# A change to a kernel

A Trainium2 kernel in Tile. Each change is traced through the code before it is run; then its result is given, and at the end why.

## The inputs

From the reference program:

~~~python
D_MODEL = 1024
BATCH = 1
SEQ = 512
DEPTH = 2
GRID_W = 64
CTX_LEN = 256
EPS = 1e-6
N_BRANCH = 4
BRANCH_W = D_MODEL // 2
CHUNK = GRID_W
CONV_W = 4
CONV_LEFT = 2
RG_W = BRANCH_W
RG_BLOCKS = 8
RG_BW = RG_W // RG_BLOCKS
RG_C = 8.0
GLA_H = 4
GLA_DK = BRANCH_W // (2 * GLA_H)
GLA_DV = BRANCH_W // GLA_H
GLA_RANK = 16
GLA_GATE_NORM = 16.0
HG_H = 4
HG_DK = 128
HG_DV = BRANCH_W // HG_H
ML_H = 4
ML_DK = BRANCH_W // ML_H
ML_DV = BRANCH_W // ML_H
N_GROUPS = 4
EXPERTS_PER_GROUP = 4
N_EXPERTS = N_GROUPS * EXPERTS_PER_GROUP
TOP_K = 2
D_EXPERT = D_MODEL // 2
MOE_BLOCK = 128
IN_WIDTH = sum(w for _, w in IN_PARTS)
kernel_name = 'hybrid_bidir_recurrent_hmoe_dit'
~~~

The reference program's inputs, by name, type and shape:

~~~text
x: float32 [1, 512, 1024]
c: float32 [1, 1024]
ctx: float32 [1, 256, 1024]
c_ctx: float32 [1024]
ada_w: float32 [2, 1024, 6144]
ada_b: float32 [2, 6144]
norm_mix_g: float32 [2, 1024]
norm_ffn_g: float32 [2, 1024]
w_in: float32 [2, 1024, 7216]
rg_conv_w: float32 [2, 4, 512]
rg_conv_b: float32 [2, 512]
rg_gate_w: float32 [2, 2, 2, 8, 64, 64]
rg_gate_b: float32 [2, 2, 2, 512]
rg_lambda: float32 [2, 2, 512]
gla_w_lr: float32 [2, 2, 16, 256]
gla_b_lr: float32 [2, 2, 256]
gla_norm_g: float32 [2, 128]
hgrn_lb_logits: float32 [2, 2, 512]
hgrn_norm_g: float32 [2, 128]
ml_conv_w: float32 [2, 4, 1024]
ml_conv_b: float32 [2, 1024]
ml_gate_b: float32 [2, 2, 2, 4]
ml_norm_g: float32 [2, 128]
w_branch: float32 [2, 4, 512, 1024]
w_merge: float32 [2, 1024, 4096]
b_merge: float32 [2, 4096]
w_out: float32 [2, 1024, 1024]
moe_w_group: float32 [2, 1024, 4]
moe_b_group: float32 [2, 4]
moe_w_expert: float32 [2, 1024, 16]
moe_b_expert: float32 [2, 16]
moe_w1: float32 [2, 16, 1024, 512]
moe_w3: float32 [2, 16, 1024, 512]
moe_w2: float32 [2, 16, 512, 1024]
final_norm_g: float32 [1024]
~~~

## The kernel

This version passes the check below. Parts that the changes do not touch are left out, as marked.

~~~python
from contextlib import ExitStack
import concourse.bass as bass
import concourse.tile as tile
from concourse import mybir
F32 = mybir.dt.float32
R32 = mybir.dt.float32r
BF16 = mybir.dt.bfloat16
I32 = mybir.dt.int32
AF = mybir.ActivationFunctionType
A = mybir.AluOpType
AX = mybir.AxisListType
PSUM = bass.MemoryType.PSUM
DRAM = bass.MemoryType.DRAM
ET = mybir.EngineType
D = 1024
KD = 8
NCTX = 256
NLAT = 512
TOK = NCTX + NLAT
NCH = TOK // 128
EPS = 1e-6
NE = 16
DE = 512
TW = 784
WT = 1024
OFF = {}
_o = 0
for _n, _w in (("rg_x", 512), ("rg_y", 512), ("gla_q", 256), ("gla_k", 256), ("gla_v", 512),
               ("gla_g", 512), ("gla_lr", 32), ("hg_q", 512), ("hg_i", 512), ("hg_f", 1024),
               ("hg_g", 512), ("ml_q", 512), ("ml_k", 512), ("ml_v", 512), ("ml_o", 512),
               ("ml_if", 16)):
    OFF[_n] = _o
    _o += _w
PACK = (("norm_mix_g", 8), ("rg_conv_w", 16), ("rg_conv_b", 4), ("rg_gate_b", 16), ("rg_lambda", 8),
        ("gla_b_lr", 4), ("gla_norm_g", 1), ("hgrn_norm_g", 1), ("ml_norm_g", 1), ("ml_conv_w", 32),
        ("ml_conv_b", 8), ("norm_ffn_g", 8))
PIN = (14, 0)
SLOTS = ((9, 10, 11, 0, 1, 2, 3, 4, 5, 6, 7, 8), (9, 10, 11, 6, 7, 8, 0, 1, 2, 3, 4, 5))
DPOS = 7
LA = (2, 1)
FILL = ((2, 4, 0, 0, 0, 0, 0), (2, 0, 0, 0, 0, 0, 0))
EU = ((0, 1, 1, 1), (1, 2, 2, 0))
ASPL = (0, 3)
class Carve:
    def __init__(self, k):
        self.k, self.cur, self.off = k, None, TW
    def tile(self, shape, dt=F32, name="", tag=None, bufs=1):
        n = 1
        for d in shape[1:]:
            n *= d
        w = n if dt != BF16 else (n + 1) // 2
        if self.off + w > TW:
            self.cur, self.off = self.k.t(), 0
        v = self.cur[: shape[0], self.off : self.off + w]
        self.off += w
        if dt != F32:
            v = v.bitcast(dt)[:, :n]
        if len(shape) == 3:
            v = v.rearrange("p (a b) -> p a b", b=shape[2])
        elif len(shape) == 4:
            v = v.rearrange("p (a b c) -> p a b c", b=shape[2], c=shape[3])
        return v
class Kern:
    def __init__(self, tc, ctx, ins, out):
        self.tc = tc
        self.nc = tc.nc
        self.ins = ins
        self.out = out
        self.ctx = ctx
        nc = self.nc
        self.V, self.S, self.G, self.T = nc.vector, nc.scalar, nc.gpsimd, nc.tensor
        self.cst = ctx.enter_context(tc.tile_pool(name="cst", bufs=1))
        self.wp = ctx.enter_context(tc.tile_pool(name="wp", bufs=1))
        self.dr = ctx.enter_context(tc.tile_pool(name="dr", bufs=1, space=DRAM))
        self.ps = ctx.enter_context(tc.tile_pool(name="ps", bufs=1, space=PSUM))
        self.n = 0
    def nm(self, s):
        self.n += 1
        return f"{s}{self.n}"
    def psum(self, tag):
        bufs = {"mm": 4, "sc": 2, "oo": 2}[tag]
        return self.ps.tile([128, 512], F32, name=self.nm(tag), tag=tag, bufs=bufs)
    def ct(self, shape, dt=F32, name="c"):
        return self.cst.tile(shape, dt, name=self.nm(name))
    def t(self, dt=F32):
        return self.mx.tile([128, TW], dt, name=self.nm("t"), tag="t", bufs=self.t_bufs)
    def tt(self):
        return self.t()[:, :TOK]
    def b24(self, dt=F32):
        return self.bp.tile([128, 8 * TOK], dt, name=self.nm("b"), tag="b24", bufs=3)
    def act(self, out, in_, func, scale=1.0, bias=0.0):
        if isinstance(bias, float) and bias not in (0.0, 1.0):
            bias = self.bias_col(bias)[: out.shape[0]]
        return self.S.activation(out, in_, func, bias=bias, scale=scale)
    def bias_col(self, v):
        if v not in self.bcols:
            c = self.ct([128, 1], name="bc")
            self.G.memset(c, v)
            self.bcols[v] = c
        return self.bcols[v]
    def consts(self):
        G, V = self.G, self.V
        self.bcols = {}
        self.ident = self.ct([128, 128], name="id")
        G.memset(self.ident, 1.0)
        G.affine_select(self.ident, self.ident, [[1, 128]], A.is_equal, 0.0, base=0, channel_multiplier=-1)
        ji = self.ct([128, 128], I32, name="ji")
        jj = self.ct([128, 128], I32, name="jj")
        G.iota(ji, [[1, 128]], base=0, channel_multiplier=0)
        G.iota(jj, [[0, 128]], base=0, channel_multiplier=1)
        V.tensor_tensor(ji, ji, jj, A.bitwise_xor)
        tmp = jj.bitcast(F32)
        self.lvl = {}
        for b in (8, 16, 32, 64):
            m = self.ct([128, 128], name="lv")
            V.tensor_scalar(m, ji, float(b), None, A.is_ge)
            V.tensor_scalar(tmp, ji, float(2 * b), None, A.is_lt)
            V.tensor_tensor(m, m, tmp, A.mult)
            self.lvl[b] = m.bitcast(I32)
        self.dgm = {}
        for b in (8, 16):
            for d in (0, 1):
                m = self.ct([128, 128], name="dg")
                V.tensor_scalar(m, ji, float(b), None, A.is_lt)
                s = 1 if d == 0 else -1
                G.affine_select(m, m, [[s, 128]], A.is_ge, 0.0, base=0, channel_multiplier=-s)
                self.dgm[b, d] = m
        self.big = []
        for d in (0, 1):
            m = self.ct([128, 128], name="bg")
            G.memset(m, 0.0)
            s = 1 if d == 0 else -1
            G.affine_select(m, m, [[s, 128]], A.is_ge, 1e30, base=0, channel_multiplier=-s)
            self.big.append(m)
        self.mk = self.ct([128, TOK + 1], name="mk")
        G.memset(self.mk, 1.0)
        G.memset(self.mk[:, 0 : TOK : 128], 0.0)
        G.memset(self.mk[:, TOK : TOK + 1], 0.0)
        self.seld = []
        for d in (0, 1):
            m = self.ct([8, 1], name="sd")
            G.memset(m, 1.0)
            s = -1 if d == 0 else 1
            G.affine_select(m, m, [[0, 1]], A.is_ge, 0.0, base=3 if d == 0 else -4, channel_multiplier=s)
            self.seld.append(m)
    def params(self, l):
        ins, G, V, T = self.ins, self.G, self.V, self.T
        rows = self.ct([128, 128], name="prow")
        P = {}
        r = 0
        for name, n in PACK:
            src = ins[name][l]
            if name in ("rg_gate_b",):
                src = src.rearrange("a b (t q) -> (a b t) q", q=128)
            elif len(src.shape) == 2:
                src = src.rearrange("a (t q) -> (a t) q", q=128)
            else:
                src = src.rearrange("(t q) -> t q", q=128)
            G.dma_start(rows[r : r + n, :], src)
            P[name] = (r, n)
            r += n
        if l == 1:
            for dd in (0, 1):
                G.dma_start(rows[r : r + 8, :], ins["hgrn_lb_logits"][dd].rearrange("a (t q) -> (a t) q", q=128))
                P["lb", dd] = (r, 8)
                r += 8
        cols = self.ct([128, 128 + 32], name="pcol")
        pt = self.psum("mm")
        T.transpose(pt[:, :r], rows[:r, :], self.ident[:r, :r])
        V.tensor_copy(cols[:, :r], pt[:, :r])
        rb = (self.mt() if l else self.wt())[:32, :128]
        G.dma_start(rb, ins["b_merge"][l].rearrange("(t q) -> t q", q=128))
        pt2 = self.psum("mm")
        T.transpose(pt2[:, :32], rb, self.ident[:32, :32])
        V.tensor_scalar(cols[:, 128:160], pt2[:, :32], 0.5, None, A.mult)
        P = {k: cols[:, a : a + n] for k, (a, n) in P.items()}
        P["hb_merge"] = cols[:, 128:160]
        return P
    def params2(self, l, P):
        ins, G, V = self.ins, self.G, self.V
        x = self.ct([128, 64], name="pext")
        P["hgate_b"] = x[:, 0:16]
        V.tensor_scalar(x[:, 0:16], P["rg_gate_b"], 0.5, None, A.mult)
        lam = P["rg_lambda"]
        w = self.ct([128, 5, 8], name="plam")
        V.tensor_scalar(w[:, 0], lam, -1.0, 0.0, A.mult, A.max)
        V.tensor_scalar(w[:, 1], lam, -1.0, None, A.mult)
        V.tensor_tensor(w[:, 1], w[:, 1], lam, A.min)
        self.act(w[:, 1], w[:, 1], AF.Exp)
        V.tensor_scalar(w[:, 2], w[:, 1], 2.0, None, A.add)
        V.reciprocal(w[:, 2], w[:, 2])
        V.tensor_tensor(w[:, 1], w[:, 1], w[:, 2], A.mult)
        V.tensor_tensor(w[:, 2], w[:, 1], w[:, 1], A.mult)
        V.memset(w[:, 3], 1.0 / 17.0)
        for c in (15, 13, 11, 9, 7, 5, 3, 1):
            V.tensor_tensor(w[:, 3], w[:, 3], w[:, 2], A.mult)
            V.tensor_scalar(w[:, 3], w[:, 3], 1.0 / c, None, A.add)
        V.tensor_tensor(w[:, 3], w[:, 3], w[:, 1], A.mult)
        V.scalar_tensor_tensor(w[:, 4], w[:, 3], 2.0, w[:, 0], A.mult, A.add)
        P["p4sp"] = x[:, 16:24]
        V.tensor_scalar(x[:, 16:24], w[:, 4], 4.0, None, A.mult)
        P["m4sp"] = x[:, 24:32]
        V.tensor_scalar(x[:, 24:32], w[:, 4], -4.0, None, A.mult)
        P["ngla_b"] = x[:, 32:36]
        V.tensor_scalar(x[:, 32:36], P["gla_b_lr"], -1.0, None, A.mult)
        for i, k in enumerate(("gla_norm_g", "hgrn_norm_g", "ml_norm_g")):
            P["h" + k] = x[:, 36 + i : 37 + i]
            V.tensor_scalar(P["h" + k], P[k], 0.5, None, A.mult)
        if l == 1:
            z = x[:, 40:48]
            V.tensor_tensor(z, P["lb", 1], P["lb", 0], A.subtract)
            self.act(z, z, AF.Exp)
            V.tensor_scalar(z, z, 1.0, None, A.add)
            V.reciprocal(z, z)
            P["hk"] = x[:, 48:56]
            V.tensor_scalar(x[:, 48:56], z, 0.5, None, A.mult)
            P["nhk"] = x[:, 56:64]
            V.tensor_scalar(x[:, 56:64], z, -0.5, None, A.mult)
        dq = self.nc.sync if l else G
        mg = self.ct([8, 4], name="mlg")
        gb = ins["ml_gate_b"][l]
        with self.nc.allow_non_contiguous_dma(reason="sixteen gate biases"):
            for d in (0, 1):
                dq.dma_start(mg[4 * d : 4 * d + 4, 0:1], gb[d, 0].unsqueeze(1))
                dq.dma_start(mg[4 * d : 4 * d + 4, 1:2], gb[d, 1].unsqueeze(1))
        G.tensor_scalar(mg[:, 2:3], mg[:, 1:2], -1.0, None, A.mult)
        P["mlg"] = mg
        mb = self.ct([128, 20], name="moeb")
        dq.dma_start(mb[:, 0:4], ins["moe_b_group"][l].unsqueeze(0).to_broadcast([128, 4]))
        dq.dma_start(mb[:, 4:20], ins["moe_b_expert"][l].unsqueeze(0).to_broadcast([128, 16]))
        P["moeb"] = mb
    def rsqrt(self, pool, x, n, scale):
        V = self.V
        w = pool.tile([128, 3, 24], F32, name=self.nm("rs"), tag="rs", bufs=3)
        a, y, z = w[:, 0, :n], w[:, 1, :n], w[:, 2, :n]
        V.tensor_scalar(a, x, scale, EPS, A.mult, A.add)
        V.tensor_scalar(y.bitcast(I32), a.bitcast(I32), 1, None, A.logical_shift_right)
        V.tensor_scalar(y.bitcast(I32), y.bitcast(I32), -1.0, float(0x5F3759DF), A.mult, A.add)
        for _ in range(3):
            V.scalar_tensor_tensor(z, y, -0.5, y, A.mult, A.mult)
            V.tensor_tensor(z, z, a, A.mult)
            V.scalar_tensor_tensor(y, z, 1.5, y, A.add, A.mult)
        return y
    def wt(self, dt=F32):
        return self.wp.tile([128, WT], dt, name=self.nm("w"), tag="w", bufs=9)
    def split(self, raw, eng=None, tile=None):
        n = raw.shape[1]
        tile = tile or (lambda: self.wt(R32))
        h = tile()[:, :n]
        lo = tile()[:, :n]
        self.S.copy(h, raw)
        (eng or self.V).tensor_tensor(lo, raw, h.bitcast(F32), A.subtract)
        return h, lo
    def wload(self, src, kt, nc_, eng=None):
        raw = self.wt()[:, : kt * nc_]
        (eng or self.nc.sync).dma_start(raw.rearrange("p (k n) -> p k n", n=nc_), src.rearrange("(k p) n -> p k n", p=128))
        h, lo = self.split(raw)
        return h.rearrange("p (k n) -> p k n", n=nc_), lo.rearrange("p (k n) -> p k n", n=nc_)
    def chunks(self, l):
        return ((0, 256), (256, 512)) if l == 0 else ((256, 512),)
    def proj(self, w, toks, kt=KD, x=None, M=128, c0=0):
        wh, wl = w
        xh, xl = x or self.u
        outs = [self.psum("mm")[:M, :n] for _, n in toks]
        for k in range(kt):
            for i, (a, b) in enumerate(((wh, xh), (wh, xl), (wl, xh))):
                for o, (t0, n) in zip(outs, toks):
                    self.T.matmul(o, a[:, k, c0 : c0 + M], b[:, k, t0 : t0 + n],
                                  start=(k == 0 and i == 0), stop=(k == kt - 1 and i == 2))
        return outs
    ALL = ((0, 256), (256, 512))
    def win(self, l, col, n=128):
        return self.ins["w_in"][l][:, col : col + n]
# ... lines 274 to 286 left out
    def evac(self, dst, outs, toks, func=AF.Copy, scale=1.0, bias=0.0, t0=0):
        for o, (a, n) in zip(outs, toks):
            self.act(dst[:, a - t0 : a - t0 + n], o, func, scale=scale, bias=bias)
    def ada_init(self, pool):
        T, V = self.T, self.V
        rows = pool.tile([24, 128], F32, name="crow")
# ... lines 293 to 297 left out
        s = pool.tile([128, 16], F32, name="cs")
        th = pool.tile([128, 16], F32, name="cth")
        ng = pool.tile([128, KD], F32, name="ng")
# ... lines 301 to 306 left out
        z = pool.tile([128, KD, 34], F32, name="ccz")
# ... lines 308 to 315 left out
        self.mod = [self.dr.tile([2, 6 * D], F32, name=f"mod{l}") for l in (0, 1)]
    def ada(self, n, P, split=None):
        for l, g in self.jobs[:n]:
            b = self.wp.tile([2, 512], F32, name=self.nm("ab"), tag="ab", bufs=3)
            self.G.dma_start(b, self.ins["ada_b"][l][g * 512 : g * 512 + 512].unsqueeze(0).to_broadcast([2, 512]))
            self.ada_mm(l, g, b, *((split, range(8), 1) if split else (self.wt, ())))
            self.ada_flush()
            self.pend = (l, P[l], g, b)
        del self.jobs[:n]
    def ada_flush(self):
        if self.pend:
            self.ada_tail(*self.pend)
        self.pend = None
    def ada_mm(self, l, g, b, tile, parts, kw=2):
        T, V = self.T, self.V
# ... lines 331 to 347 left out
    def ada_tail(self, l, P, g, b):
# ... lines 349 to 362 left out
        if part == 4:
            gr = self.wp.tile([2, 512], F32, name=self.nm("ab"), tag="ab", bufs=3)
# ... lines 365 to 368 left out
    def modrow(self, dst, l, part, which):
        self.nc.sync.dma_start(dst, self.mod[l][which, part * D : part * D + D].unsqueeze(0).to_broadcast([128, D]))
    def norm_mix(self, l, pool, hget):
        V, S, G, T = self.V, self.S, self.G, self.T
        AB = self.AB[l]
        uh = self.b24(R32).rearrange("p (k t) -> p k t", t=TOK)
        ul = self.b24(R32).rearrange("p (k t) -> p k t", t=TOK)
        st = pool.tile([128, NCH], F32, name=self.nm("ss"), tag="ss", bufs=1)
        for c in range(0, NCH, 2):
            w = 1 if c < 2 else 0
            hs = []
            for j in (c, c + 1):
                h = hget(j)
                junk = pool.tile([128, D], BF16, name=self.nm("jk"), tag="jk", bufs=1)
                S.activation(junk, h, AF.Square, accum_out=st[:, j : j + 1])
                hs.append(h)
            rs = self.rsqrt(pool, st[:, c : c + 2], 2, 1.0 / D)
            for j in (0, 1):
                if j:
                    S.activation(hs[j], hs[j], AF.Copy, scale=rs[:, j : j + 1])
                else:
                    V.tensor_scalar(hs[j], hs[j], rs[:, j : j + 1], None, A.mult)
            ts = slice(c * 128, c * 128 + 256)
            for a in range(0, KD, 2):
                pt = self.psum("mm")
                for i in (0, 1):
                    for j in (0, 1):
                        T.transpose(pt[:, i * 256 + j * 128 : i * 256 + j * 128 + 128], hs[j][:, (a + i) * 128 : (a + i + 1) * 128], self.ident)
                u = self.mt()
                for i in (0, 1):
                    k = a + i
                    s = slice(i * 256, i * 256 + 256)
                    if i:
                        V.tensor_scalar(u[:, s], pt[:, s], AB[:, w, 0, k : k + 1], AB[:, w, 1, k : k + 1], A.mult, A.add)
                    else:
                        self.act(u[:, s], pt[:, s], AF.Identity, scale=AB[:, w, 0, k : k + 1], bias=AB[:, w, 1, k : k + 1])
                uv = u.rearrange("p (k t) -> p k t", t=256)
                S.copy(uh[:, a : a + 2, ts], uv)
                (V if a % 4 else G).tensor_tensor(ul[:, a : a + 2, ts], uv, uh[:, a : a + 2, ts].bitcast(F32), A.subtract)
        self.u = (uh, ul)
    def first_norm(self, pool, X, c, xt=None):
        V, S, T = self.V, self.S, self.T
        if xt is None:
            xt = pool.tile([128, KD, TOK], F32, name="xt")
        st = pool.tile([128, 2], F32, name=self.nm("ss"), tag="ss", bufs=2)
        for j in (c, c + 1):
            self.nc.sync.dma_start(X[:, j], self.ins["ctx"][0][j * 128 : j * 128 + 128] if j < 2 else self.ins["x"][0][(j - 2) * 128 : (j - 1) * 128])
        for j in (0, 1):
            junk = pool.tile([128, D], BF16, name=self.nm("jk"), tag="jk", bufs=1)
# ... lines 418 to 433 left out
    def first_mod(self, xt, k0):
        V, S, G = self.V, self.S, self.G
        AB = self.AB[0]
        if k0 == 0:
            self.u = [self.b24(R32).rearrange("p (k t) -> p k t", t=TOK) for _ in (0, 1)]
        uh, ul = self.u
        for k in range(k0, k0 + 4):
            self.act(xt[:, k, :NCTX], xt[:, k, :NCTX], AF.Identity, scale=AB[:, 1, 0, k : k + 1], bias=AB[:, 1, 1, k : k + 1])
            V.tensor_scalar(xt[:, k, NCTX:], xt[:, k, NCTX:], AB[:, 0, 0, k : k + 1], AB[:, 0, 1, k : k + 1], A.mult, A.add)
            S.copy(uh[:, k], xt[:, k])
            (G if k % 2 else V).tensor_tensor(ul[:, k], xt[:, k], uh[:, k].bitcast(F32), A.subtract)
    def yout(self, y, src, i, keep=None):
        if i >= (4 if keep is None else keep):
            self.kept[i] = src
        else:
            self.G.dma_start(y[i], src)
    def newy(self, l, br):
        n = TOK - self.chunks(l)[0][0]
        return self.dr.tile([4, 128, n], F32, name=f"y{l}{br}")
# ... lines 453 to 468 left out
    def mt(self):
        return self.mtp.tile([128, 512], F32, name=self.nm("mt"), tag="mt", bufs=5)
    def rg(self, l, P):
        V, S, G, T = self.V, self.S, self.G, self.T
# ... lines 473 to 552 left out
    def groups(self, l):
        return ((0, 3), (3, 3)) if l == 0 else ((2, 4),)
    def gscan(self, l, q, kk, cc, sg, bd, heads, vs):
        V, S, G, T = self.V, self.S, self.G, self.T
# ... lines 557 to 560 left out
        for d in (0, 1):
# ... lines 562 to 567 left out
            dec = self.mx.tile([128, NCH], F32, name=self.nm("dc"), tag="dc", bufs=4)
# ... lines 569 to 590 left out
        def prod(kx, qx):
            res = []
            for hi, (p0, K, h) in enumerate(heads):
                for c0, n in grp:
                    ps = self.psum("sc")
                    for j in range(n):
                        s = slice((c0 + j) * 128, (c0 + j) * 128 + 128)
                        T.matmul(ps[:, j * 128 : j * 128 + 128], kx[p0 : p0 + K, s], qx[p0 : p0 + K, s], start=True, stop=True)
                    yield hi, c0, n, ch3(ps[:, : n * 128])
        for d in (0, 1):
            B = bd // 2
# ... lines 602 to 620 left out
        B = bd
# ... lines 622 to 665 left out
    def gate(self, l, gate_col, sig):
        V = self.V
# ... lines 668 to 679 left out
    def finish(self, l, o, hg, gt, y, i, keep=None):
        V, S, G, T = self.V, self.S, self.G, self.T
# ... lines 682 to 688 left out
        ss = self.mx.tile([128, NCH], F32, name=self.nm("fs"), tag="fs", bufs=2)
# ... lines 690 to 700 left out
    def cumsum(self, dst, src, d, rows=128):
        mk = self.mk[:rows]
        if d == 0:
            self.V.tensor_tensor_scan(dst, mk[:, 0:TOK], src, 0.0, A.mult, A.add)
        else:
            self.V.tensor_tensor_scan(dst[:, ::-1], mk[:, TOK:0:-1], src[:, ::-1], 0.0, A.mult, A.add)
    def small_in(self, l, P):
        V, S, G, T = self.V, self.S, self.G, self.T
# ... lines 709 to 714 left out
        tmp = self.mx.tile([128, KD, 16], F32, name=self.nm("tif"), tag="tif", bufs=1)
# ... lines 716 to 746 left out
        mp = self.mx.tile([8, 2, NCH], F32, name=self.nm("mp"), tag="mp", bufs=1)
# ... lines 748 to 765 left out
        dm = self.dr.tile([2, 8, TOK], F32, name=f"mlr{l}")
# ... lines 767 to 769 left out
    def small_cols(self, rt):
        V, T = self.V, self.T
        pt = self.psum("sc")
        for c in range(NCH):
            T.transpose(pt[:, c * 40 : c * 40 + 40], rt[:, c * 128 : c * 128 + 128], self.ident[:40, :40])
        col = self.mx.tile([128, NCH, 40], F32, name=self.nm("colt"), tag="colt", bufs=1)
        V.tensor_copy(col.rearrange("p c i -> p (c i)"), pt[:, : NCH * 40])
        return col
    def gla(self, l, P, lr):
        V, S, G, T = self.V, self.S, self.G, self.T
# ... lines 780 to 814 left out
    def hgrn(self, l, P):
        V, S, G, T = self.V, self.S, self.G, self.T
# ... lines 817 to 853 left out
    def mlstm(self, l, P, col, dm):
        V, S, G, T = self.V, self.S, self.G, self.T
# ... lines 856 to 858 left out
        W = 129
# ... lines 860 to 862 left out
        for h in range(4):
# ... lines 864 to 947 left out
            for c0, n in grp:
                for d in (0, 1):
# ... lines 950 to 958 left out
                    dn = self.mx.tile([128, 4], F32, name=self.nm("dn"), tag="dn", bufs=3)[:, :n]
# ... lines 960 to 972 left out
    def merge(self, l, P, br, y, acd, fin):
        V, S, G = self.V, self.S, self.G
# ... lines 975 to 996 left out
    def outproj(self, l, P, fin, hsrc, hm, rows, ep):
        V, S, G, T = self.V, self.S, self.G, self.T
# ... lines 999 to 1006 left out
        if l == 0:
            H = lambda c: b2[:, c * D : c * D + D]
        else:
            b3 = self.mx.tile([128, nt * D], F32, name="h2")
            H = lambda c: b3[:, c * D : c * D + D]
# ... lines 1012 to 1030 left out
        kc = self.rt.tile([128, 2, 20], F32, name=self.nm("kc"), tag="kc", bufs=1)
        for w in ws:
            V.tensor_tensor(kc[:, w], pk[:, 20 * w : 20 * w + 20], P["moeb"], A.add)
        st = self.rt.tile([128, NCH, 4], F32, name=self.nm("s2"), tag="s2", bufs=1)
# ... lines 1035 to 1071 left out
        rs = self.rt.tile([128, NCH], F32, name=self.nm("rsf"), tag="rsf", bufs=1)
# ... lines 1073 to 1075 left out
        lg = self.rt.tile([128, nt, 20], F32, name=self.nm("lg"), tag="lg", bufs=1)
# ... lines 1077 to 1096 left out
    def norm_ffn(self, l, H, rs, u2d, rows):
        V, G = self.V, self.G
        c0 = self.chunks(l)[0][0] // 128
        for j in range(NCH - c0):
            w = 1 if c0 + j < 2 else 0
            u2 = self.wt()
            for m, s in ((TOK, slice(0, TOK)), (256, slice(TOK, D))):
                V.scalar_tensor_tensor(u2[:, s], H(j)[:, s], rs[:, j : j + 1], rows[w, 4, m], A.mult, A.mult)
                (V if j % 3 == 0 else G).tensor_tensor(u2[:, s], u2[:, s], rows[w, 3, m], A.add)
            self.nc.sync.dma_start(u2d[j * 128 : j * 128 + 128, :], u2)
    def first_max(self, rp, x, nt, g=1):
        V = self.V
        tl = lambda sh, nm: rp.tile([128, nt] + ([g] if g > 1 else []) + sh, F32, name=self.nm(nm))
# ... lines 1110 to 1120 left out
    def route(self, l, lg):
        V, S, G, T = self.V, self.S, self.G, self.T
# ... lines 1123 to 1125 left out
        NS = 2 if l == 0 else 0
        NO = 12 if l == 0 else 8
        NB = NE + NS + NO
        n2 = 2 * nt
        io = dict(allow_small_or_imprecise_dtypes=True)
        self.w4 = rp.tile([128, 4], F32, name=self.nm("w4"))
        G.iota(self.w4, [[-1, 4]], base=4, channel_multiplier=0, **io)
        one = rp.tile([128, 128], BF16, name=self.nm("one"))
        G.memset(one, 1.0)
        ls = rp.tile([128, 128], BF16, name=self.nm("ls"))
        G.affine_select(ls, one, [[1, 128]], A.is_gt, 0.0, base=0, channel_multiplier=-1)
        eid = rp.tile([128, 16], F32, name=self.nm("eid"))
        G.iota(eid, [[1, 16]], base=0, channel_multiplier=0, **io)
        ir = rp.tile([128, 128], F32, name=self.nm("ir"))
        G.iota(ir, [[1, 128]], base=0, channel_multiplier=0, **io)
        val = rp.tile([128, 2, n2], F32, name=self.nm("val"))
        for c in (0, 1):
            G.iota(val[:, 0, c * nt : c * nt + nt], [[128, nt]], base=0, channel_multiplier=1, **io)
        onesr = rp.tile([128, 16], F32, name=self.nm("onr"))
# ... lines 1145 to 1148 left out
        e2 = rp.tile([128, nt, 4, 4], F32, name=self.nm("e2"))
        V.scalar_tensor_tensor(e2, oh1, -1e30, eg, A.mult, A.add)
        m2, oh2 = self.first_max(rp, e2, nt, 4)
        OH = rp.tile([128, 2, nt, 16], F32, name=self.nm("OH"))
# ... lines 1153 to 1155 left out
        O = rp.tile([128, nt, 16], BF16, name=self.nm("O"))
# ... lines 1157 to 1165 left out
        ci = rp.tile([128, 16], I32, name=self.nm("ci"))
        V.tensor_scalar(ci, pc, -1.0, None, A.add)
        ov = rp.tile([128, 16], I32, name=self.nm("ov"))
        V.tensor_scalar(ov, ci, 7, None, A.arith_shift_right)
        ri = rp.tile([128, nt * 16], I32, name=self.nm("ri"))
        V.tensor_copy(ri, pr)
        bi_ = rp.tile([128, nt * 16], I32, name=self.nm("bi"))
# ... lines 1173 to 1176 left out
        ovf = rp.tile([128, 16], F32, name=self.nm("ovf"))
        if NS:
            c2 = rp.tile([128, 16], F32, name=self.nm("c2"))
# ... lines 1180 to 1182 left out
            cmp = rp.tile([128, 16, 16], F32, name=self.nm("cmp"))
            V.tensor_tensor(cmp, c2.unsqueeze(2).to_broadcast([128, 16, 16]), c2.unsqueeze(1).to_broadcast([128, 16, 16]), A.is_gt)
            pos = rp.tile([128, 16], F32, name=self.nm("pos"))
            V.tensor_reduce(pos, cmp, AX.X, A.add)
            top = rp.tile([128, 16], F32, name=self.nm("top"))
# ... lines 1188 to 1193 left out
        inc = rp.tile([128, 16], F32, name=self.nm("inc"))
        V.tensor_tensor_scan(inc, onesr, ovf, 0.0, A.mult, A.add)
        nv = self.rt.tile([1, 1], I32, name=self.nm("nv"))
        V.tensor_copy(nv, inc[0:1, 15:16])
        exc = rp.tile([128, 16], F32, name=self.nm("exc"))
        V.tensor_tensor(exc, inc, ovf, A.subtract)
        bc = lambda x: x.unsqueeze(1).to_broadcast([128, nt, 16])
        df = rp.tile([128, 16], F32, name=self.nm("df"))
# ... lines 1202 to 1204 left out
        sb = rp.tile([128, nt, 16], F32, name=self.nm("sb"))
        V.tensor_tensor(sb, blk, bc(df), A.add)
        V.scalar_tensor_tensor(sb, blk, 0.0, sb, A.is_gt, A.mult)
        if NS:
            t4 = rp.tile([128, nt, 16], F32, name=self.nm("t4"))
            V.scalar_tensor_tensor(t4, blk, 1.0, bc(top), A.is_equal, A.mult)
            t5 = rp.tile([128, nt, 16], F32, name=self.nm("t5"))
# ... lines 1212 to 1215 left out
        bk = rp.tile([128, n2], F32, name=self.nm("bk"))
        rr = rp.tile([128, n2], F32, name=self.nm("rr"))
        t6 = rp.tile([128, n2, 16], F32, name=self.nm("t6"))
# ... lines 1219 to 1223 left out
        for c in (0, 1):
            o = rp.tile([128, nt, 128], F32, name=self.nm("o1"))
            V.tensor_tensor(o, ir.unsqueeze(1).to_broadcast([128, nt, 128]), rr[:, c * nt : c * nt + nt].unsqueeze(2).to_broadcast([128, nt, 128]), A.is_equal)
            o1 += [o[:, j] for j in range(nt)]
        o2 = [rp.tile([128, n2, NB], F32, name=self.nm("o2")) for _ in range(3)]
        V.tensor_tensor(o2[2], ir[:, :NB].unsqueeze(1).to_broadcast([128, n2, NB]), bk.unsqueeze(2).to_broadcast([128, n2, NB]), A.is_equal)
        V.tensor_tensor(o2[0], o2[2], val[:, 0].unsqueeze(2).to_broadcast([128, n2, NB]), A.mult)
        ti = self.rt.tile([128, NB], I32, name=self.nm("ti"))
        ws = self.rt.tile([128, NB], F32, name=self.nm("ws"))
        def table(i, dst):
            pk = self.psum("oo")[:, :NB]
            for q in range(n2):
                T.matmul(pk, o1[q], o2[i][:, q], start=q == 0, stop=q == n2 - 1)
            V.tensor_copy(dst, pk)
        table(0, ti)
        slot = self.rt.tile([128, 2, nt], I32, name=self.nm("slot"))
        V.scalar_tensor_tensor(slot.rearrange("p c j -> p (c j)"), bk, 128.0, rr, A.mult, A.add)
        pe = None
        if NS:
            pq = rp.tile([1, 16, 16], F32, name=self.nm("pq"))
            V.tensor_tensor(pq, pos[0:1].unsqueeze(1).to_broadcast([1, 16, 16]), eid[0:1].unsqueeze(2).to_broadcast([1, 16, 16]), A.is_equal)
            V.tensor_tensor(pq, pq, eid[0:1].unsqueeze(1).to_broadcast([1, 16, 16]), A.mult)
            pf = rp.tile([1, 16], F32, name=self.nm("pf"))
            V.tensor_reduce(pf, pq, AX.X, A.add)
            pe = self.rt.tile([1, 16], I32, name=self.nm("pe"))
            V.tensor_copy(pe, pf)
        ex = rp.tile([128, nt, 4], F32, name=self.nm("ex"))
        V.tensor_tensor(ex, lg[:, :, 0:4], gmax.unsqueeze(2).to_broadcast([128, nt, 4]), A.subtract)
        S.activation(ex, ex, AF.Exp)
        pg = rp.tile([128, nt], F32, name=self.nm("pg"))
# ... lines 1254 to 1257 left out
        dm = rp.tile([128, nt], F32, name=self.nm("dm"))
        V.tensor_reduce(dm, m2, AX.X, A.add)
        S.activation(dm, dm, AF.Exp)
        d1 = rp.tile([128, nt], F32, name=self.nm("d1"))
# ... lines 1262 to 1267 left out
        eo = rp.tile([1, NO], F32, name=self.nm("eo"))
        z1 = rp.tile([1, NO, 16], F32, name=self.nm("z1"))
        z2 = rp.tile([1, NO, 16], F32, name=self.nm("z2"))
# ... lines 1271 to 1277 left out
        ei = self.rt.tile([1, NO], I32, name=self.nm("ei"))
        V.tensor_copy(ei, eo)
        return dict(ws=ws, slot=slot, ti=ti, ei=ei, nv=nv, pe=pe, nt=nt, NO=NO, NS=NS, base=base)
    def unit(self, l):
        m, q = divmod(SLOTS[l][self.un % 12], 3)
        if self.ring[m] is None:
            self.ring[m] = self.b24()
        self.un += 1
        return self.ring[m][:, q * 2048 : q * 2048 + 2048]
# ... lines 1287 to 1300 left out
    def eload(self, l, e):
        return list(self.eparts(l, e))[-1]
    def resident(self, us, done={}):
        def get(i):
            if i in done:
                return done[i]
            m, q = divmod(i, 2)
            self.sp += 1
            return self.split(us[m][:, q * WT : q * WT + WT], eng=self.G if self.sp % 3 == 0 else self.V)
        return get
    def streamed(self, l, e):
        ws = [self.ins[k][l, bass.ds(e, 1)].rearrange("o a b -> (o a) b") for k in ("moe_w1", "moe_w3", "moe_w2")]
        def get(i):
            raw = self.wt()
            if i < 8:
                src = ws[i // 4].rearrange("(p k) n -> p k n", k=8)[:, 2 * (i % 4) : 2 * (i % 4) + 2]
            else:
                src = ws[2].rearrange("(p k) n -> p k n", k=4)[:, i - 8 : i - 7]
            self.nc.sync.dma_start(raw.rearrange("p (k n) -> p k n", n=src.shape[2]), src)
            return self.split(raw)
        return get
    def xprep(self, idx, u2d, early=False):
        V, S, T = self.V, self.S, self.T
        mp = self.mp
        x = self.wt() if early else mp.tile([128, D], F32, name=self.nm("x"), tag="x", bufs=2)
        self.G.indirect_dma_start(out=x, out_offset=None, in_=u2d, in_offset=bass.IndirectOffsetOnAxis(ap=idx, axis=0))
        xh = mp.tile([128, KD, 128], R32, name=self.nm("xh"), tag="xh", bufs=2)
        xl = mp.tile([128, KD, 128], R32, name=self.nm("xl"), tag="xl", bufs=2)
# ... lines 1329 to 1337 left out
    def mlp(self, xs, wcol, get, ydst):
        for _ in self.block(xs, wcol, get, ydst):
            pass
    def block(self, xs, wcol, get, ydst):
        V, S, T = self.V, self.S, self.T
# ... lines 1343 to 1366 left out
        hh = mp.tile([128, 4, 128], R32, name=self.nm("hh"), tag="hh", bufs=1)
        hl = mp.tile([128, 4, 128], R32, name=self.nm("hl"), tag="hl", bufs=1)
        f = lambda z: z.rearrange("p k t -> p (k t)")
        S.copy(f(hh), pt)
        V.tensor_tensor(f(hl), pt, f(hh).bitcast(F32), A.subtract)
        yield 8
        py = [self.psum("oo"), self.psum("oo")]
        for k in range(4):
            wh, wl = get(8 + k)
            for i, (a, b) in enumerate(((hh, wh), (hl, wh), (hh, wl))):
                for e in (0, 1):
                    T.matmul(py[e], a[:, k], b[:, 512 * e : 512 * e + 512], start=(k == 0 and i == 0), stop=(k == 3 and i == 2))
        yo = mp.tile([128, D], F32, name=self.nm("yo"), tag="yo", bufs=2)
        for e in (0, 1):
            s = slice(512 * e, 512 * e + 512)
            if self.g2 is None:
                S.activation(yo[:, s], py[e], AF.Copy, scale=wcol)
            else:
                V.scalar_tensor_tensor(yo[:, s], py[e], wcol, self.g2[:, s], A.mult, A.mult)
        self.nc.scalar.dma_start(ydst, yo)
    def moe(self, l, rt, pre, u2d, yd):
        tc, nc = self.tc, self.nc
        NS, NO, ei, ti, ws = rt["NS"], rt["NO"], rt["ei"], rt["ti"], rt["ws"]
        row = lambda b: yd[128 * b : 128 * b + 128, :]
        self.g2 = None
        if l == 1:
            self.g2 = self.mp.tile([128, D], F32, name="g2l")
            self.modrow(self.g2, l, 5, 0)
        xs = self.xprep(ti[:, 0:1], u2d, True)
        done = {0: self.split(pre[0][0][:, :WT], tile=lambda: self.mp.tile([128, WT], R32, name=self.nm("x"), tag="x", bufs=2))}
        nov = nc.values_load(rt["nv"], min_val=0, max_val=NO)
        with tc.If(nov > 0):
            with tc.For_i(0, nov, 1) as b:
                eb = nc.values_load(ei[:, bass.ds(b, 1)], engines=[ET.SP], min_val=0, max_val=NE - 1)
                ix = self.mp.tile([128, 1], I32, name=self.nm("ix"), tag="ix", bufs=1)
                wx = self.mp.tile([128, 1], F32, name=self.nm("wx"), tag="wx", bufs=1)
                self.V.tensor_copy(ix, ti[:, bass.ds(b + (NE + NS), 1)])
                self.V.tensor_copy(wx, ws[:, bass.ds(b + (NE + NS), 1)])
                self.mlp(self.xprep(ix, u2d, True), wx, self.streamed(l, eb), yd[bass.ds(128 * (b + (NE + NS)), 128), :])
        order = list(range(NE - NS))
        order[DPOS:DPOS] = range(NE - NS, NE)
        jobs = [(s, b) for s in order for b in ((s, s + NS) if s >= NE - NS and NS else (s,))]
        hs = {}
        def start(i):
            s, b = jobs[i]
            if s not in hs:
                if s < len(pre):
                    hs[s] = pre[s]
                elif NS and s > 1:
                    hs[s] = self.eload(l, nc.values_load(rt["pe"][:, s : s + 1], engines=[ET.SP], min_val=0, max_val=NE - 1))
                else:
                    hs[s] = self.eload(l, PIN[l] + s)
            x = self.xprep(ti[:, b : b + 1], u2d) if i else xs
            return self.block(x, ws[:, b : b + 1], self.resident(hs[s], {} if i else done), row(b))
        cur, n = start(0), 0
        for i in range(len(jobs)):
            while n < 7:
                next(cur)
                n += 1
                if n == 4 and i + 1 < len(jobs):
                    nxt = start(i + 1)
            next(cur)
            n = 0
            if i + 1 < len(jobs):
                for _ in range(LA[0]):
                    next(nxt)
                    n += 1
            next(cur)
            if i + 1 < len(jobs):
                for _ in range(LA[1]):
                    next(nxt)
                    n += 1
            next(cur, None)
            cur = nxt
    def combine(self, l, rt, yd, hm, pool):
        V, S, G = self.V, self.S, self.G
        c0 = rt["base"] // 128
        g2 = {}
        for w in (0, 1) if l == 0 else ():
            g2[w] = self.wt()
            self.modrow(g2[w], l, 5, w)
        H = self.hx[:, : rt["nt"] * D].rearrange("p (c d) -> p c d", d=D)
        for j in range(rt["nt"]):
            self.nc.sync.dma_start(H[:, j], hm[(c0 + j) * 128 : (c0 + j) * 128 + 128, :])
        def get(j):
            ys = []
            for k in (0, 1):
                yt = pool.tile([128, D], F32, name=self.nm("yt"), tag=(("x", "yo"), ("xh", "xl"))[j % 2][k], bufs=2)
                G.indirect_dma_start(out=yt, out_offset=None, in_=yd,
                                     in_offset=bass.IndirectOffsetOnAxis(ap=rt["slot"][:, k, j : j + 1], axis=0))
                ys.append(yt)
            h = H[:, j]
            if l == 0:
                V.tensor_tensor(ys[1], ys[1], ys[0], A.add)
                (G if j > 1 else V).tensor_tensor(ys[1], ys[1], g2[1 if c0 + j < 2 else 0], A.mult)
            else:
                (G if j == 3 else V).tensor_tensor(ys[1], ys[1], ys[0], A.add)
            V.tensor_tensor(h, h, ys[1], A.add)
            return h
        return get
    def run(self):
        tc, ins = self.tc, self.ins
        self.sp, self.kept, self.early = 0, {}, False
        self.pend = None
        self.jobs = [(0, g) for g in range(4, 12)] + [(1, g) for g in range(12)]
        self.rt = self.ctx.enter_context(tc.tile_pool(name="rt", bufs=1))
        self.bp = self.ctx.enter_context(tc.tile_pool(name="bp", bufs=1))
        self.consts()
        P = [None, None]
        u2d = [self.dr.tile([n, D], F32, name=f"u2d{l}") for l, n in enumerate((TOK, NLAT))]
        hm = [self.dr.tile([TOK, D], F32, name=f"hm{l}") for l in (0, 1)]
        h1 = self.dr.tile([TOK, D], F32, name="h1")
        yd = [self.dr.tile([128 * n, D], F32, name=f"yd{l}") for l, n in enumerate((NE + 14, NE + 8))]
        def hsrc(c, dst):
            src = ins["ctx"][0][c * 128 : c * 128 + 128] if c < 2 else ins["x"][0][(c - 2) * 128 : (c - 1) * 128]
            self.nc.scalar.dma_start(dst, src)
        def hsrc1(c, dst):
            self.nc.scalar.dma_start(dst, h1[c * 128 : c * 128 + 128, :])
        with tc.tile_pool(name="np", bufs=1) as pool:
            self.ada_init(pool)
            bias = {}
            for g in range(4):
                bias[g] = pool.tile([2, 512], F32, name=f"ab{g}")
                self.nc.gpsimd.dma_start(bias[g], ins["ada_b"][0][g * 512 : g * 512 + 512].unsqueeze(0).to_broadcast([2, 512]))
            X = self.b24().rearrange("p (c d) -> p c d", d=D)
            ar = lambda dt=F32: self.wt(dt) if dt == R32 else pool.tile([128, WT], F32, name=self.nm("ar"), tag="ar", bufs=6)
            xt = self.first_norm(pool, X, 0)
            self.ada_mm(0, 0, bias[0], ar, ASPL)
            self.first_norm(pool, X, 2, xt)
            self.ada_mm(0, 2, bias[2], ar, ASPL)
            self.first_norm(pool, X, 4, xt)
            self.ada_mm(0, 1, bias[1], ar, ASPL)
            self.ada_tail(0, self.ng, 0, bias[0])
            self.ada_tail(0, self.ng, 2, bias[2])
            self.first_mod(xt, 0)
            self.ada_mm(0, 3, bias[3], ar, ASPL)
            self.ada_tail(0, self.ng, 1, bias[1])
            self.ada_tail(0, self.ng, 3, bias[3])
            self.first_mod(xt, 4)
            P[0] = self.params(0)
            self.params2(0, P[0])
        for l in (0, 1):
            with tc.tile_pool(name=f"mt{l}", bufs=1) as self.mtp:
                with tc.tile_pool(name=f"mx{l}", bufs=1) as self.mx:
                    self.t_bufs = 21
                    n = TOK - self.chunks(l)[0][0]
                    acd = [self.dr.tile([8, 128, n], F32, name=f"ac{l}{i}") for i in range(3)]
                    fin = None
                    for i, y in enumerate(self.rg(l, P[l])):
                        if l == 0 and i == 0:
                            P[1] = self.params(1)
                            self.params2(1, P[1])
                        self.ada(FILL[l][0], P)
                        if i == 3:
                            lr, rtt, dm = self.small_in(l, P[l])
                    self.ada(FILL[l][1], P)
                    a, b = (NE + 2, NE + 14) if l == 0 else (NE, NE + 8)
                    col = []
                    for br, gen in ((1, self.gla(l, P[l], lr)), (2, self.hgrn(l, P[l])), (3, self.mlstm(l, P[l], col, dm))):
                        mg = self.merge(l, P[l], br - 1, y, acd, fin)
                        for y in gen:
                            if not col:
                                col.append(self.small_cols(rtt))
                            for _ in range(4 if br == 1 else 2):
                                next(mg)
                                self.ada(FILL[l][br + 1], P, self.t)
                                if br > 1 and a < b:
                                    zt = self.mt()
                                    self.G.memset(zt, 0.0)
                                    self.G.dma_start(yd[l][128 * a : 128 * a + 128, :].rearrange("p (q d) -> p q d", d=512),
                                                     zt.unsqueeze(1).to_broadcast([128, 2, 512]))
                                    a += 1
                        list(mg)
                with tc.tile_pool(name=f"hp{l}", bufs=1) as hp:
                    self.hx = hp.tile([128, 8 * TOK], F32, name=f"hx{l}")
                    with tc.tile_pool(name=f"mo{l}", bufs=1) as self.mx:
                        self.t_bufs = (14, 8)[l]
                        fin = self.hx.rearrange("p (k t) -> p k t", t=TOK)
                        for _ in self.merge(l, P[l], 3, y, acd, fin):
                            self.ada(FILL[l][5], P, self.t)
                        self.ada_flush()
                        rows = self.ffn_rows(l)
                        self.un = 0
                        ep = self.eparts(l, PIN[l])
                        H, rs, lg = self.outproj(l, P[l], fin, hsrc if l == 0 else hsrc1, hm[l], rows, ep)
                        self.ada(FILL[l][6], P)
                        for us in ep:
                            pass
                        pre = [us]
                        rt = self.route(l, lg)
                        self.norm_ffn(l, H, rs, u2d[l], rows)
                        self.ada_flush()
                    pre.append(self.eload(l, PIN[l] + 1))
                    with tc.tile_pool(name=f"mp{l}", bufs=1) as self.mp:
                        self.moe(l, rt, pre, u2d[l], yd[l])
                        get = self.combine(l, rt, yd[l], hm[l], self.mp)
                        if l == 0:
                            def hget(c):
                                h = get(c)
                                self.nc.sync.dma_start(h1[c * 128 : c * 128 + 128, :], h)
                                return h
                            self.norm_mix(1, self.mp, hget)
                        else:
                            fg = self.wt()
                            self.nc.sync.dma_start(fg, ins["final_norm_g"].unsqueeze(0).to_broadcast([128, D]))
                            ss = self.mp.tile([128, 4], F32, name="fss")
                            for j in range(0, 4, 2):
                                hs = [get(j), get(j + 1)]
                                for i in (0, 1):
                                    jk = self.mp.tile([128, D], BF16, name=self.nm("jk"), tag="jk", bufs=1)
                                    self.S.activation(jk, hs[i], AF.Square, accum_out=ss[:, j + i : j + i + 1])
                                rs = self.rsqrt(self.mp, ss[:, j : j + 2], 2, 1.0 / D)
                                for i in (0, 1):
                                    self.V.scalar_tensor_tensor(hs[i], hs[i], rs[:, i : i + 1], fg, A.mult, A.mult)
                                    t = (j + i) * 128
                                    self.nc.sync.dma_start(self.out[0][t : t + 128, :], hs[i])
def kernel(**inputs):
    import numpy as np
    import concourse.bacc as bacc
    from concourse.bass_utils import run_bass_kernel_spmd
    arrs = {k: np.ascontiguousarray(v) for k, v in inputs.items()}
    nc = bacc.Bacc("TRN2", target_bir_lowering=False, num_devices=1)
    ins = {k: nc.dram_tensor(f"in_{k}", v.shape, mybir.dt.from_np(v.dtype), kind="ExternalInput").ap() for k, v in arrs.items()}
    out = nc.dram_tensor("out_y", (1, NLAT, D), F32, kind="ExternalOutput").ap()
    with tile.TileContext(nc) as tc, ExitStack() as ctx:
        Kern(tc, ctx, ins, out).run()
    r = run_bass_kernel_spmd(nc, [{f"in_{k}": v for k, v in arrs.items()}], core_ids=[0])
    return r.results[0]["out_y"]
~~~

## The check

Each version is built for the chip and then run in the instruction-level simulator with its race detector on. The run must end, and the outputs must be finite and agree with the reference within bounds. A version can fail by a data race, a semaphore race, a deadlock, NaN or inf, wrong values, a read of memory that it has not written, or a refusal by the build. The simulator fills memory that was never written with NaN and refuses most reads of bytes that still belong to an earlier tile. Tile gives a tile its slot at its first write; tiles of one tag take their slots in the order in which the code first writes them, while other ready work may be reordered; a deadlock over slots is found when the kernel is built.

## Change 1, to the kernel above

~~~diff
--- before.py
+++ after.py
@@ -38,7 +38,7 @@
 SLOTS = ((9, 10, 11, 0, 1, 2, 3, 4, 5, 6, 7, 8), (9, 10, 11, 6, 7, 8, 0, 1, 2, 3, 4, 5))
 DPOS = 7
 LA = (2, 1)
-FILL = ((2, 4, 0, 0, 0, 0, 0), (2, 0, 0, 0, 0, 0, 0))
+FILL = ((2, 1, 0, 0, 0, 0, 3), (1, 0, 0, 0, 0, 0, 0))
 EU = ((0, 1, 1, 1), (1, 2, 2, 0))
 ASPL = (0, 3)
 class Carve:
~~~

### Trace

1. There is one hunk, and it alters only `FILL`.
   - Layer 0: entry 1 goes from 4 to 1, and entry 6 from 0 to 3.
   - Layer 1: entry 0 goes from 2 to 1.
   - The entries are counts passed to `self.ada(n, P)`. They touch `self.jobs`, `self.pend`, the "ab" tag (3 slots), the "w" tag (9 slots), PSUM in `ada_mm`, and the DRAM rows `self.mod[l]`. No shape or index changes directly.

2. What must the jobs cover? `self.jobs = [(0, g) for g in range(4, 12)] + [(1, g) for g in range(12)]` holds 8 + 12 = 20 jobs. Each job is one 512-column group of a 6·1024-column row, so part = g // 2. `ada` takes `self.jobs[:n]` and then runs `del self.jobs[:n]`. No printed line drains whatever is left at the end. Groups 0 to 3 of layer 0 are handled directly in the "np" block.

3. How often does `rg` yield? Its body is left out, but printed facts bound it.
   - `if i == 3:` creates `lr, rtt, dm`, which `gla` and `small_cols` need, so there are at least four yields.
   - A branch is 512 wide, which is four 128-row tiles, and `newy` has shape `[4, 128, n]`. Four trips fit.
   - In the passing code four trips give 4·2 = 8 jobs, then 4, then 4·2 = 8 in layer 1, or exactly 20.
   - Eight trips would also give 16 + 4 = 20 in layer 0, but the passing layer 1 entry of 2 would then do nothing.
   
   Four is strongly indicated, though not printed.

4. Layer 0 by hand with four trips. Trip 0 sets `P[1]` and then runs (0,4) and (0,5). A middle trip, i = 2, runs (0,8) and (0,9). The last trip runs (0,10) and (0,11). `self.ada(FILL[l][1], P)` with 1 runs (1,0) and leaves it in `pend`. Entries 2 to 5 are 0. `self.ada_flush()` before `ffn_rows(0)` writes the tail of (1,0).

5. Does the moved work arrive in time for `norm_mix(1, ...)`? `self.ada(FILL[l][6], P)` with 3 runs (1,1), (1,2) and (1,3). The tails of the first two are flushed inside the loop. The tail of (1,3) is flushed by `self.ada_flush()` after `self.norm_ffn`. `norm_mix(1, self.mp, hget)` reads `self.AB[1]` after that, so groups 0 to 3 are traced before the read. This part closes.

6. Can the moved calls jam slots? `split` is None there, so `ada_mm` gets `self.wt, ()`. The bias is an "ab" tile, and `pend` keeps only one across a call; three slots cover that one and its successor, plus the `gr` tile of part 4, which these jobs do not reach. `eparts` is still partly advanced at that point and its body is left out, as is `ada_mm`. No printed line shows a cycle over "w".

7. Layer 1 with four trips and entry 0 equal to 1: trip 0 runs (1,4), trip 1 (1,5), trip 2 (1,6) and the last trip (1,7). Entries 1 to 6 are all 0, so every later `ada` call runs no job. The flush before `ffn_rows(1)` completes (1,7). Total: 8 + 1 + 3 + 4 = 16. Jobs (1,8), (1,9), (1,10) and (1,11) stay in the list.

8. Who reads those groups? Groups 8 and 9 are part 4 and groups 10 and 11 are part 5. `norm_ffn` multiplies by `rows[w, 4, m]`; the lines loading these rows are in `ffn_rows`, left out. Printed in `moe`: `if l == 1:` then `self.modrow(self.g2, l, 5, 0)`, which DMAs `self.mod[1][0, 5120:6144]`. Columns 5120:6144 are the output of groups 10 and 11, and no job for them runs.

9. Could another tile or default supply the bytes? `self.mod` is a fresh `dr.tile([2, 6 * D])` per layer with its own name, and no printed memset fills it. The only printed route to those columns is an `ada` job. The suspicion stands: the DMA reads DRAM columns that were never written. Left to run on, their NaN fill would reach `yo` through `self.g2[:, s]` and then the output, so a NaN report is the second name for the same fault.

10. Would eight `rg` yields rescue it? Then 16 + 1 + 3 = 20 and nothing is lost. Step 3 makes that unlikely.

11. Ranking: the missing layer 1 groups are certain on every schedule once `rg` yields four times. The slot question in step 6 shows no fault. The forecast is a read of never-written modulation rows in layer 1, met at the part 4 row load or, at the latest, at `modrow(..., 5, 0)`.

Verdict before the run: it reads memory that it has not written, or goes out of bounds (chance of passing: 6 in 100).

### Result

The version produced NaN or inf.

~~~text
NonfiniteError: mod1_164 has 98304 nan elements, 100%
~~~

## Trying a fix

Steps 7 to 9 found it: `mod1_164` is `self.mod[1]`, and 98304 is 128 × 768, likely the `TOK`-wide part 4 row load. Groups 8 to 11 lack jobs. Four extra jobs after layer 1's `rg` restore 20 while its per-trip 1 stays.

~~~diff
--- before.py
+++ after.py
@@ -39,5 +39,5 @@
 DPOS = 7
 LA = (2, 1)
-FILL = ((2, 1, 0, 0, 0, 0, 3), (1, 0, 0, 0, 0, 0, 0))
+FILL = ((2, 1, 0, 0, 0, 0, 3), (1, 4, 0, 0, 0, 0, 0))
 EU = ((0, 1, 1, 1), (1, 2, 2, 0))
 ASPL = (0, 3)
~~~

With four trips, layer 0 runs 8 + 1 + 3 jobs and layer 1 runs 4 + 4, which is 20, and the flush before `ffn_rows(1)` completes (1,11). The added call takes the same path as layer 0's former four jobs. The "ab" tag still holds at most the pending bias, the new one and `gr`, so three slots suffice. The remaining risks are a slot cycle over "w" or PSUM in left-out code, and a later fault hidden until now; both look small. Chance of passing: 90 in 100.

The patched version passed the check.

The pass, not tried on a chip, confirms that jobs (1,8) to (1,11), traced before the layer 1 reads, remove the NaN; it does not identify the load, whose body in `ffn_rows` is left out. The patch cures the fault by supplying the missing work. It keeps the layer 0 move and the layer 1 count of 1 per `rg` trip, and, against the first kernel, no longer spreads all eight of layer 1's jobs over those trips: the last four run after them.

## Why change 1 failed

Every job has to run before its columns are read. The rule comes from the code: only `self.ada(n, P)` consumes `self.jobs`, and nothing drains the remainder. Before the change, with four `rg` trips, the counts 2, 4 and 2 covered the list exactly. A chip is harmed too: by the code, those modulation rows are never computed, so the rows loaded would hold leftover data.

The trace in hindsight. Steps 7 to 9 decided it and hold. Step 9 foresaw the report through "a NaN report is the second name for the same fault".

Step 3's guess of four yields is supported: with eight, step 10's 16 + 1 + 3 = 20 would leave nothing unwritten, against the message. Step 11's "at the part 4 row load" rests on left-out `ffn_rows`; the count in the message fits it and not `modrow`. Step 6, on left-out `ada_mm` and `eparts`, is eased by the pass, which keeps the layer 0 counts 2, 1 and 3.

To carry over. When a change moves counts in a table that drains a work list, multiply each entry by the trips of its loop and check that the sum covers the whole list before the results are read, since nothing here drains the remainder.
